# A change to a kernel

A Trainium2 kernel in raw Bass. Each change is traced through the code before it is run; then its result is given, and at the end why.

## The inputs

From the reference program:

~~~python
D_MODEL = 1024
BATCH = 1
SEQ = 512
DEPTH = 1
MEM_LEN = 256
RET_HEADS = 4
RET_HEAD_DIM = 128
RET_WIDTH = RET_HEADS * RET_HEAD_DIM
DIFF_HEADS = 4
DIFF_HALF_DIM = 64
DIFF_V_DIM = 2 * DIFF_HALF_DIM
DIFF_WIDTH = DIFF_HEADS * DIFF_V_DIM
MIX_WIDTH = RET_WIDTH + DIFF_WIDTH
IN_COLS = 4 * RET_WIDTH + 3 * DIFF_WIDTH
MEM_HEADS = 4
MEM_HEAD_DIM = D_MODEL // MEM_HEADS
D_FF = 2816
CHUNK = 128
Q_BLOCK = 128
EPS = 1e-6
NEG_BIG = -1e30
NEG_INF = -1e30
BIG = 1e30
NSA_HEADS = 16
NSA_GROUPS = 4
NSA_HPG = NSA_HEADS // NSA_GROUPS
NSA_DH = 64
NSA_SCALE = NSA_DH ** -0.5
CMP_BLOCK = 32
CMP_STRIDE = 16
CMP_HIDDEN = 128
SEL_BLOCK = 64
SEL_TOPK = 16
N_LOCAL_FORCED = 2
WINDOW = 512
SEL_QBLOCK = 32
WIN_QBLOCK = 128
ML_HEADS = 4
ML_DH = 128
ML_CHUNK = 64
CONV_WIDTH = 4
MEM_DH = 128
MEM_SCALE = MEM_DH ** -0.5
D_FF_2 = -(-8 * D_MODEL // (3 * 256)) * 256
N_BRANCH = 3
NSA_Q = NSA_HEADS * NSA_DH
NSA_KV = NSA_GROUPS * NSA_DH
ML_W = ML_HEADS * ML_DH
def setup_inputs(seed=0):
    out = dict(first_inputs(seed))
    for name, value in second_inputs(seed + 1).items():
        if name != "x":
            out[name + "_2"] = value
    return out
def setup_inputs(seed=0):
    import zlib
    import numpy as np
    out = dict(_drawn_inputs(seed))
    spreads = {}
    factors = {'norm_ffn1': 3.304,
     'ret_norm': 5.545,
     'diff_q_norm': 4.184,
     'diff_k_norm': 4.155,
     'diff_norm': 3.497,
     'norm_mem_q': 8.0,
     'norm_mem_kv': 8.0,
     'mem_q_norm': 8.0,
     'mem_k_norm': 8.0,
     'norm_ffn2': 6.054,
     'cmp_pe_k_2': 64.0,
     'ml_conv_b_2': 28.545,
     'g_mem_2': 5.377,
     'cmp_w1_k_2': 5.018,
     'cmp_w2_k_2': 5.064,
     'cmp_pe_v_2': 8.0,
     'ml_head_g_2': 8.0}
    for name, (base, spread) in spreads.items():
        noise = np.random.default_rng([zlib.crc32(name.encode()), seed]).standard_normal(out[name].shape)
        drawn = base * np.exp(spread * noise) if base else spread * noise
        out[name] = __import__('jax').numpy.asarray(drawn.astype(out[name].dtype))
    for name, factor in factors.items():
        out[name] = (out[name] * factor).astype(out[name].dtype)
    return out
~~~

## The kernel

This version passes the check below. Parts that the changes do not touch are left out, as marked.

~~~python
from contextlib import ExitStack, contextmanager
import numpy as np
import concourse.bass as bass
from concourse import mybir
F32 = mybir.dt.float32
F32R = mybir.dt.float32r
ACT = mybir.ActivationFunctionType
ALU = mybir.AluOpType
AX = mybir.AxisListType
P = 128
D = 1024
T = 512
M = 256
KD = D // P
TT = T // P
MT = M // P
FF = 2816
KF = FF // P
# ... lines 19 to 21 left out
CMP_L, CMP_S, CMP_N = 32, 16, 31
GATE_COLS = 56
# ... lines 24 to 38 left out
K_ID, K_ONE, K_BLK = 0, 128, 256
# ... lines 40 to 42 left out
K_CUM = 1024
K_CADD = 1536
# ... lines 45 to 64 left out
MIX = dict(products=36, splits=36, highs=36, free0=8, free1=8, free2=7, free3=2, free4=25, free5=25, free6=18, free7=8,
# ... lines 66 to 70 left out
KV1 = dict(products=16, splits=16, highs=16, pieces=2, free0=2, free1=2, free2=2, free3=2, free4=1, free5=1, free6=1, free7=2, sqs=1, rcp=1, rinv=1,
           turned=1, dve=2)
# ... lines 73 to 78 left out
NSA = dict(products=16, splits=16, highs=16, free0=7, free1=9, free2=9, qkhighs=3 * GROUPS, free3=STEPS + 1, free4=STEPS + 1,
           free5=STEPS, free6=STEPS + 1, free7=2 * GROUPS, twins=GROUPS, cscores=GROUPS, cmps=GROUPS, cexps=GROUPS,
           cprobs=GROUPS, cturned=GROUPS, scores=2 * STEPS, exps=2 * STEPS, probs=2 * STEPS, turned=2 * STEPS, outs=8,
# ... lines 82 to 94 left out
def panels_finished(s):
    made = 3 * 24 + sum(sum(woven_records(a)) for a in range(5, s))
# ... lines 97 to 103 stand in the diff
KV2 = dict(products=8, free2=1, free6=1, free4=1, free5=1)
MEM2 = dict(products=4, splits=4, highs=4, free0=2, free1=2, scores=8, free4=4, free5=4, negmax=8, dve=16, probs=8,
            turned=8, free6=8, outs=4, free7=4)
CAT = dict(hhis=16, hlos=16)
MERGE = dict(products=6, splits=6, highs=6, free0=3, free1=3, dve=2)
STREAM = [
    (KF // 2, FFN_UP, [8] * 4), (1, FFN_DOWN, [k for k in CHUNKS for _ in range(KD)]),
    (1, KV1, [8] * 16), (1, MIX, [8] * 36), (1, MEMA, [8] * 16),
# ... lines 112 to 126 left out
    def at(self, name, more=0):
        value = self.base.get(name, 0) + more
        if self.turn is not None and self.events.get(name, 0):
            value = self.turn * self.events[name] + value
        return value
# ... lines 132 to 144 left out
def build(nc, xT, memT, mem2T, par, con, tab, headtab, w8, w7, w4, gatew, cmpw1, cmpw2, outT):
    with ExitStack() as ctx:
        def sb(name, *shape):
            return ctx.enter_context(nc.sbuf_tensor(name, [P, *shape], F32))
        def sbr(name, *shape):
            return ctx.enter_context(nc.sbuf_tensor(name, [P, *shape], F32R))
        def sem(name):
            return ctx.enter_context(nc.semaphore(name))
        bank = [ctx.enter_context(nc.psum_tensor(f"bank{b}", [P, 512], F32)) for b in range(8)]
        x = sb("x", KD, T)
        hhi, hlo = sbr("hhi", KD, T), sbr("hlo", KD, T)
        def twofold(name, *shape):
            with nc.sbuf_tensor(name + "_r", [P, *shape], F32R) as rounded:
                pass
            return sb(name, *shape), rounded
        hid, hid_r = twofold("hid", KF, T)
        with nc.sbuf_tensor("bigr", [P, KD, T], F32R) as bigr:
            pass
        big = sb("big", KD * T)
        memh, memh_r = twofold("memh", KD, M)
        slot = [sb(f"slot{s}", KD, P) for s in range(RING)]
        slot += [hid[:, t:t + 2, :].rearrange("p a (b c) -> p (a b) c", c=P) for t in (16, 20)]
        parts = [sbr(f"parts{s}", 2, KD, P) for s in range(2)]
# ... lines 168 to 174 stand in the diff
        rinv = sb("rinv", T)
        silu, silu_r = twofold("silu", 3, T)
        qs, qs_r = twofold("qs", 2, T)
        ks, ks_r = twofold("ks", 2, T)
        vs, vs_r = twofold("vs", T)
        PT, PT_r = twofold("PT", TT, T)
        sc = sb("sc", 2, T)
        ex = sb("ex", 3, T)
        lanes = sb("lanes", 64)
# ... lines 184 to 190 stand in the diff
        stores = [(bigr[:, 0:4, :], bigr[:, 4:8, :]), (hhi, hlo)]
        w1c = big[:, :].rearrange("p (l h) -> p l h", l=CMP_L)
        sq = sc
        xp = silu[:, :, :].rearrange("p a t -> p (a t)")[:, 0:2 * (T + 3)].rearrange("p (c t) -> p c t", c=2)
        h32 = hid[:, 8:16, :]
# ... lines 196 to 203 left out
        kc_both = hid_r[:, 15, 0:GROUPS * 64].rearrange("p (g a) -> p g a", g=GROUPS)
        kc_parts = kc_both.rearrange("p g (a b) -> p g a b", a=2)[:, :, :, 0:CMP_N]
        hidk = hid[:, 13, 0:GROUPS * CMP_N]
        hidv = hid[:, 14, :].rearrange("p (g a b) -> p g a b", g=GROUPS, a=4)
# ... lines 208 to 213 stand in the diff
        km = big8[:, 4:8, :]
        vm = memh[:, :, :].rearrange("p k m -> p (k m)").rearrange("p (t c) -> p t c", t=MT)
# ... lines 216 to 223 left out
        quarter = tables_r[:, 0:2 * TT * P].rearrange("p (c k n) -> p c k n", c=2, k=TT)
        memory_parts = (hid_r[:, 16:20, :].rearrange("p (c a) (b n) -> p c (a b) n", c=2, n=P), parts[0], parts[1])
        mem_high, mem_low = (hid_r[:, 4 * c:4 * c + 4, :].rearrange("p a (b m) -> p (a b) m", b=2) for c in range(2))
        merge_parts = (parts[0], parts[1], parts[0], quarter, parts[1], quarter)
        cross_high, cross_low = hid_r[:, 8:16, :], hid_r[:, 0:8, :]
        cross_parts = {10: bigr[:, 0:4, :].rearrange("p (c a) (b n) -> p c (a b) n", c=2, n=P),
                       11: hid_r[:, 16:20, :].rearrange("p (c a) (b n) -> p c (a b) n", c=2, n=P)}
# ... lines 231 to 239 left out
        ident, ones, blocks64 = consts[:, K_ID:K_ID + P], consts[:, K_ONE:K_ONE + P], consts[:, K_BLK:K_BLK + P]
# ... lines 241 to 251 left out
        q_heads = ((qs_r[:, 0, :], qs_r[:, 1, :], vs_r[:, :], hid_r[:, 6, :]),
                   (silu_r[:, 2, :], hid_r[:, 14, :], hid_r[:, 21, :], hid_r[:, 7, :]))
# ... lines 254 to 257 left out
        gain = sb("gain", KD)
        warm = sb("warm", 16)
        least_square = sb("least_square", HEADS, TT)
        sum_square = sb("sum_square", TT)
        x_loaded = [sem(f"x{k}_loaded") for k in range(4)]
        params_loaded = sem("params_loaded")
        consts_loaded = sem("consts_loaded")
# ... lines 265 to 270 stand in the diff
        strips = sem("head_strip_loaded")
        twins = sem("key_twins_copied")
        decays = sem("decay_strip_loaded")
        stored = sem("stored")
        free = [sem(f"bank{b}_free") for b in range(8)]
        products = sem("panel_products")
        stats = sem("sums_over_partitions")
        scores = sem("scores_made")
        turned = sem("probs_turned")
        outs = sem("attention_out")
# ... lines 281 to 289 left out
        h32s = sem("h_tiles")
# ... lines 291 to 293 left out
        probs = sem("probabilities")
# ... lines 295 to 304 left out
        dves = sem("vector_steps")
# ... lines 306 to 311 left out
        acts = sem("scalar_steps")
# ... lines 313 to 316 left out
        mspreads = sem("gate_maxima_spread")
# ... lines 318 to 321 left out
        msteps = sem("memory_square_steps")
        gscaled = sem("gates_scaled_by_the_norm")
        longer = sem("first_half_of_a_longer_panel_split")
# ... lines 325 to 330 stand in the diff
            n = Counts()
            panel = {8: 0, 7: 0, 4: 0}
            source = {8: w8, 7: w7, 4: w4}
            before = RING
            for phase, (turns, events, ktiles) in enumerate(STREAM):
# ... lines 336 to 338 left out
                if events is KV1:
                    for p in range(16):
# ... lines 341 to 344 left out
                        for h in range(2):
                            part = src[6 * h + w:6 * h + w + 2].rearrange("b p k c -> p b (k c)")
                            dst = slot[p % RING][:, 4 * h:4 * h + 4, :].rearrange("p (b k) c -> p b (k c)", b=2)
                            sp.dma_start(dst, part).then_inc(loaded[p % RING], 16)
# ... lines 349 to 451 left out
        def _(pool):
# ... lines 453 to 457 left out
            def add_square(k, parity, width=T):
                pool.wait_ge(squares, n.at("squares", k + 1))
                pool.wait_ge(sums, n.at("sums", k))
                pool.tensor_tensor(ssum[:, 0:width], ssum[:, 0:width], sq[:, parity, 0:width],
                                   ALU.add).then_inc(sums, 1)
# ... lines 463 to 467 left out
            def split(nth, j, product=None, kt=KD, load=1, halves=False, pieces=1, pair=None):
# ... lines 469 to 473 left out
                if product != "act":
                    pool.tensor_tensor(high, w, nought.unsqueeze(2).to_broadcast([P, KD, P]), ALU.add).then_inc(highs, 1)
                pool.wait_ge(highs, n.at("highs", nth + 1))
                if halves:
                    pool.tensor_tensor(low[:, 0:4, :], w[:, 0:4, :], high[:, 0:4, :].bitcast(F32),
                                       ALU.subtract).then_inc(longer, 1)
# ... lines 480 to 486 left out
                pool.tensor_tensor(low, w, high.bitcast(F32), ALU.subtract).then_inc(splits, 1)
# ... lines 488 to 497 left out
            def ffn_split(nth, made):
                high, low = (parts[nth][:, c, :, :] for c in range(2))
                pool.wait_ge(highs, made + nth + 1)
                pool.tensor_tensor(low, slot[nth][:, :, :], high.bitcast(F32), ALU.subtract).then_inc(splits, 1)
# ... lines 502 to 530 left out
            def memory_split(p, base):
                high, low = (memory_parts[p % 3][:, c, :, :] for c in range(2))
                pool.wait_ge(highs, base + p + 1)
                pool.tensor_tensor(low, slot[p % RING][:, :, :], high.bitcast(F32), ALU.subtract).then_inc(splits, 1)
            ffn(True, memory_split)
            n.past(NORM)
            for p in range(1, 16):
# ... lines 538 to 543 stand in the diff
                pool.tensor_tensor(mix_low[k], hid[:, k, :], mix_high[k].bitcast(F32), ALU.subtract).then_inc(plows, 1)
            split(30, 30 % RING, "act", pair=third)
            clear_sum(0)
# ... lines 547 to 553 left out
            n.past(MIX)
# ... lines 555 to 557 left out
            for a in range(3):
                pool.wait_ge(hhis, n.at("hhis", a + 4))
                pool.tensor_tensor(cross_low[:, a + 3, :], hid[:, a + 3, :], cross_high[:, a + 3, :].bitcast(F32),
                                   ALU.subtract).then_inc(plows, 1)
# ... lines 562 to 573 left out
            n.past(MEMA)
            n.past(RAW)
            ffn(True)
# ... lines 577 to 582 stand in the diff
                split(j, j, j - 1 if j >= 2 else -KV2["products"])
            n.past(CMP)
            for p in range(16):
                split(p, p % RING, p - 1, load=1 + p // RING, pieces=2)
            probs_made = n.at("probs", NSA["probs"])
            n.past(NSA)
            for p in range(16):
                if p == 2:
                    pool.wait_ge(probs, probs_made)
# ... lines 592 to 597 left out
            with n.turns(pool, KD, MERGE):
                for q in range(6):
# ... lines 600 to 602 left out
                    pool.tensor_tensor(low, slot[q][:, 0:kt, :], high.bitcast(F32), ALU.subtract).then_inc(splits, 1)
# ... lines 604 to 609 left out
            for k in range(TAIL):
                pool.wait_ge(dves, n.at("dve", k + 1))
                pool.tensor_tensor(x[:, k, :], x[:, k, :], big8[:, k, :], ALU.add).then_inc(xs, 1)
        @block.tensor
        def _(pe):
# ... lines 615 to 671 left out
            def norm_columns(summed=None, emptied_at=None):
# ... lines 673 to 676 left out
                pe.wait_ge(free[3], n.at("free3") if emptied_at is None else emptied_at)
# ... lines 678 to 700 left out
                    tile_columns(k, events.get("free3", 0))
# ... lines 702 to 1135 left out
            def turn_pair(h, pair):
                pe.wait_ge(probs, n.at("probs", 2 * h + pair + 1))
# ... lines 1138 to 1142 left out
                mm.then_inc(turned, 1)
            def memory_out(h, c):
# ... lines 1145 to 1150 left out
                mm.then_inc(outs, 1)
# ... lines 1152 to 1286 left out
            def group_product(g):
                emptied(g % 2, g // 2)
                h_panel(g, bank[g % 2][:, :], ready=None if g else n.at("hlos"))
# ... lines 1290 to 1295 stand in the diff
                                       ident[0:4, 0:4], start=True, stop=True)
# ... lines 1297 to 1308 stand in the diff
            emptied(2)
            for t in range(TT):
                mm = pe.matmul(bank[2][:, t * GATE_COLS:(t + 1) * GATE_COLS], gate_rows[:, t * P:(t + 1) * P],
                               ident[0:GATE_COLS, 0:GATE_COLS], start=True, stop=True)
            mm.then_inc(gates_made, 1)
            group_product(2)
# ... lines 1315 to 1330 stand in the diff
            n.past(GATES)
            def sparse_panel(c, a, b, ahead={}):
                at = PANEL_BANK[c]
                p, out = c if c < 3 else c + 4, bank[at][:, :]
                high, low = (parts[p % 2][:, part, :, :] for part in range(2))
# ... lines 1336 to 1338 left out
                for m in range(a, b):
                    k = m // 2 if m < 16 else m - 16
                    mm = pe.matmul(out, (low if m < 16 and m % 2 else high)[:, k, :], (hhi if m < 16 else hlo)[:, k, :],
# ... lines 1342 to 1366 left out
            mm.then_inc(turned, 1)
# ... lines 1368 to 1429 left out
            def turn_sparse(s):
                pe.wait_ge(probs, n.at("probs", 2 * s + 2))
                for odd in range(2):
# ... lines 1433 to 1436 left out
                    mm.then_inc(turned, 1)
            def sparse_out(c):
# ... lines 1439 to 1453 left out
                if br == 1:
                    mm.then_inc(outs, 1)
# ... lines 1456 to 1486 left out
            pe.wait_ge(acts, n.at("acts"))
            def gated_panel(c, a, b):
# ... lines 1489 to 1493 left out
                for m in range(a, b):
                    k = m // 2 if m < 16 else m - 16
                    mm = pe.matmul(out, (low if m < 16 and m % 2 else high)[:, k, :], (hhi if m < 16 else hlo)[:, k, :],
# ... lines 1497 to 1499 left out
            def gated_values(q):
                high, low = (parts[(2 + q) % 2][:, part, :, :] for part in range(2))
                pe.wait_ge(splits, n.at("splits", 2 + q + 1))
                for m in range(24):
# ... lines 1504 to 1507 left out
                    mm = pe.matmul(out, (hhi if m < 16 else hlo)[:, 2 * q + j, t * P:(t + 1) * P],
                                   (low if m < 16 and m % 2 else high)[:, j::2, :],
# ... lines 1510 to 1521 stand in the diff
                emptied(4 + j % 2, 1 + 2 * i + j // 2)
                pe.matmul(bank[4 + j % 2][:, 0:T - j * P], ks[:, i % 2, j * P:(j + 1) * P], qs[:, i % 2, j * P:T],
                          start=True, stop=True).then_inc(scores, 1)
            def gated_out(i, j):
# ... lines 1526 to 1536 left out
                if j == TT - 1:
                    mm.then_inc(outs, 1)
# ... lines 1539 to 1599 left out
            def second_out(h):
# ... lines 1601 to 1605 left out
                mm.then_inc(outs, 1)
# ... lines 1607 to 1685 left out
        def _(act):
            n = Counts()
            act.dma_start(params[:, :], par).then_inc(params_loaded, 16)
            act.dma_start(consts[:, :], con).then_inc(consts_loaded, 16)
            for k in range(4):
# ... lines 1691 to 1697 stand in the diff
                    act.wait_ge(sums, n.at("sums", k - 1))
                act.activation(sq[:, parity, 0:source.shape[1]], source, ACT.Square).then_inc(squares, 1)
# ... lines 1700 to 1722 left out
            def copy(out, source, b, scale=1.0):
                act.activation(out, source, ACT.Copy, scale=scale).then_inc(free[b], 1)
            def high_part(nth, j, product, load=1, kt=KD):
# ... lines 1726 to 1728 left out
                act.activation(parts[nth % 2][:, 0, 0:kt, :], slot[j][:, 0:kt, :], ACT.Copy).then_inc(highs, 1)
            def out_product(source, written, count, events, square_of, freed=0, following=False):
# ... lines 1731 to 1733 left out
                for k in range(KD):
                    act.activation(hhi[:, k, :], source[:, k, :], ACT.Copy).then_inc(hhis, 1)
# ... lines 1736 to 1739 left out
                if following:
# ... lines 1741 to 1743 left out
                    act.activation(parts[0][:, 0, :, :], slot[0][:, :, :], ACT.Copy).then_inc(highs, 1)
# ... lines 1745 to 1753 left out
            def raw_tile(k, g):
                act.activation(hhi[:, k, :], x[:, k, :], ACT.Copy, scale=params[:, g + k:g + k + 1]).then_inc(hhis, 1)
# ... lines 1756 to 1767 left out
            def ffn_up():
# ... lines 1769 to 1777 left out
                for part in EARLY:
# ... lines 1779 to 1783 left out
                    for k in part[1]:
                        act.activation(stores[0][0][:, k, :], hid[:, k, :], ACT.Copy).then_inc(hhis, 1)
# ... lines 1786 to 1798 left out
            def ffn_down(square_of, memory=False, begin=None):
                def hidden_highs(c, since=0, until=None):
                    k0 = sum(CHUNKS[:c])
                    for k in range(since, until or CHUNKS[c]):
                        act.activation(stores[c % 2][0][:, k, :], hid[:, k0 + k, :], ACT.Copy).then_inc(hhis, 1)
# ... lines 1804 to 1806 left out
                for q in range(2, DOWN):
# ... lines 1808 to 1826 left out
                    if q == 3 * KD and begin is not None:
                        act.wait_ge(hlos, n.at("hlos", sum(CHUNKS[:2])))
                        act.wait_ge(mems, n.at("mems"))
                        act.activation(mem_high, memh[:, :, :], ACT.Copy).then_inc(mem_highs, 1)
# ... lines 1831 to 1841 left out
            def memory_high(p, done, made, more=0):
# ... lines 1843 to 1846 left out
                act.activation(memory_parts[p % 3][:, 0, :, :], slot[p % RING][:, :, :], ACT.Copy).then_inc(highs, 1)
# ... lines 1848 to 1857 left out
            def place_turned(k, i, blocks):
                act.wait_ge(turned, n.at("turned", k + 1))
# ... lines 1860 to 1885 left out
            for k in range(KD):
                act.wait_ge(h32s, n.at("h32s", k + 1))
                act.activation(hhi[:, k, :], h32[:, k, :], ACT.Copy).then_inc(hhis, 1)
# ... lines 1889 to 1943 left out
            def high_tile(k, high=hhi):
                act.activation(high[:, k, :], hid[:, k, :], ACT.Copy).then_inc(hhis, 1)
            def mixed_tile(k):
                act.activation(mix_high[k], hid[:, k, :], ACT.Copy).then_inc(hhis, 1)
# ... lines 1948 to 1960 left out
            for i in range(HEADS):
                q, k, rq, rk, rg = range(8 + 5 * i, 13 + 5 * i)
                if i >= 1:
# ... lines 1964 to 1967 left out
                    act.wait_ge(outs, n.at("outs", 2 * (i - 1) + 1))
# ... lines 1969 to 1974 left out
                if i >= 1:
                    act.wait_ge(outs, n.at("outs", 2 * (i - 1) + 2))
# ... lines 1977 to 2012 left out
            act.wait_ge(outs, n.at("outs", 2 * i + 1))
            head_squares(NORM_D[i], 7, hid[:, i + HEADS, :], dn_gain)
            act.wait_ge(outs, n.at("outs", 2 * i + 2))
# ... lines 2016 to 2019 left out
            act.activation(third[:, 0, :, :], slot[30 % RING][:, :, :], ACT.Copy).then_inc(highs, 1)
# ... lines 2021 to 2041 left out
            act.activation(third[:, 0, :, :], slot[38 % RING][:, :, :], ACT.Copy).then_inc(highs, 1)
# ... lines 2043 to 2061 left out
            def place_pair(h, pair):
                act.wait_ge(turned, n.at("turned", 2 * h + pair + 1))
                copy(PT[:, 2 * (h % 2):2 * (h % 2) + 2, pair * M:(pair + 1) * M],
                     bank[6][:, :].rearrange("p (j n) -> p j n", j=MT), 6)
            def place_out(h, c):
                act.wait_ge(outs, n.at("outs", 2 * h + c + 1))
# ... lines 2068 to 2072 left out
            for h in range(HEADS):
# ... lines 2074 to 2090 left out
                if last:
                    for p in (10, 11):
                        act.wait_ge(loaded[p % RING], 16 * n.at(f"loads{p % RING}", 1 + p // RING))
                        act.activation(cross_parts[p][:, 0, :, :], slot[p % RING][:, :, :], ACT.Copy).then_inc(highs, 1)
# ... lines 2095 to 2103 left out
            for c in range(2):
                act.wait_ge(outs, n.at("outs", 7 + c))
                act.activation(cross_high[:, 6 + c, :], bank[(7, 2)[c]][:, :], ACT.Copy).then_inc(hhis, 1)
# ... lines 2107 to 2120 left out
            for rows_to in range(2):
                half = slice(64 * rows_to, 64 * rows_to + 64)
                act.dma_start(w1k[half, :, :], cmpw1[0:64, rows_to:CMP_L:2, :]).then_inc(cmp_loaded, 16)
                act.dma_start(w1v[half, :, :], cmpw1[64:P, 1 - rows_to:CMP_L:2, :]).then_inc(cmp_loaded, 16)
# ... lines 2125 to 2129 left out
            for k in range(KD):
                act.wait_ge(h32s, n.at("h32s", k + 1))
                act.activation(hhi[:, k, :], h32[:, k, :], ACT.Copy).then_inc(hhis, 1)
                if k == 3:
                    act.wait_ge(spreads, n.at("spreads", 2))
# ... lines 2135 to 2140 stand in the diff
                copy(k2[:, 2 * b:2 * b + 2, :], bank[at][:, :].rearrange("p (h m) -> p h m", h=2), at)
            for t in range(MT):
                copy(v2[:, t, :], bank[4 + t][:, :], 4 + t)
            n.past(KV2)
            act.wait_ge(outs, n.at("outs", 1))
            copy(gate_rows, bank[7][0:GATE_COLS, :], 7)
# ... lines 2147 to 2149 left out
            def place_group(g):
                b = g % 2
                act.wait_ge(products, n.at("products", g + 1))
                act.activation(keys2[0:64, g, :, :].rearrange("p r a -> p a r"),
                               bank[b][0:64, :].rearrange("p (a r) -> p a r", r=CMP_S), ACT.Copy)
# ... lines 2155 to 2161 left out
            act.activation(gates[:, :, :], g4[:, :, 0:48], ACT.Sigmoid).then_inc(acts, 1)
            act.wait_ge(free[2], n.at("free2", 1))
            act.activation(lf[:, 3, :, :], ifp[:, :, 4:8], ACT.Abs).then_inc(acts, 1)
            act.wait_ge(acts, 2)
            act.activation(lf[:, 3, :, :], lf[:, 3, :, :], ACT.Exp, scale=-1.0).then_inc(acts, 1)
            act.wait_ge(acts, 3)
            act.activation(lf[:, 3, :, :], lf[:, 3, :, :], ACT.Ln, bias=1.0).then_inc(acts, 1)
# ... lines 2169 to 2172 left out
            act.wait_ge(free[3], n.at("free3", 2))
            act.activation(least_square[:, :, :], least_square[:, :, :], ACT.Exp, scale=-2.0).then_inc(acts, 1)
# ... lines 2175 to 2189 left out
            act.activation(pebias[:, 0:1], bank[3][:, bias_at:bias_at + 1], ACT.Copy).then_inc(acts, 1)
            act.wait_ge(acts, n.at("acts", 1))
            act.activation(hidk, bank[3][:, 0:all_n], ACT.Silu, bias=pebias[:, 0:1]).then_inc(free[3], 1)
            act.wait_ge(turned, n.at("turned", 1))
            act.activation(pebias[:, 1:2], bank[6][:, bias_at:bias_at + 1], ACT.Copy).then_inc(acts, 1)
            act.wait_ge(acts, n.at("acts", 2))
# ... lines 2196 to 2201 left out
            act.activation(kc_parts[:, :, 0, :], bank[3][:, 0:all_n].rearrange("p (g b) -> p g b", g=GROUPS),
                           ACT.Copy).then_inc(kc_highs, 1)
# ... lines 2204 to 2209 left out
            def place_sparse(s):
                row = s % 4
                for odd in range(2):
                    act.wait_ge(turned, n.at("turned", 2 * s + odd + 1))
# ... lines 2214 to 2228 left out
            for s in range(STEPS + 3):
# ... lines 2230 to 2246 left out
                if s >= 10 and s % 8 == 3 or s == STEPS + 2:
                    c = (s - 8) // 8
                    act.wait_ge(outs, n.at("outs", c + 1))
# ... lines 2250 to 2272 left out
            def gated_squares(i):
                act.wait_ge(outs, n.at("outs", i + 1))
# ... lines 2275 to 2320 left out
            def second_out(h):
                act.wait_ge(outs, n.at("outs", h + 1))
                copy(hid[:, 12 + h, :], bank[7][:, :], 7)
            def merge_high(q, product, load=1):
# ... lines 2325 to 2327 left out
                act.activation(merge_parts[q][:, 0, 0:kt, :], slot[q][:, 0:kt, :], ACT.Copy).then_inc(highs, 1)
            def branch_high(k):
                act.activation(cat_high[k], hid[:, k, :], ACT.Copy).then_inc(hhis, 1)
# ... lines 2331 to 2400 left out
        def _(dve):
# ... lines 2402 to 2580 left out
            def row_scores(i, row):
                width = (row + 1) * P
                for m in range(2):
                    a = 2 * (row % 2) + m
                    dve.wait_ge(scores, n.at("scores", 12 * i + 2 * row + m + 1))
                    dve.tensor_tensor_reduce(scm[a][:, 0:width], bank[4 + m][:, 0:width], strip[:, T - width:T], 1.0, -3e38,
                                             ALU.add, ALU.max, maxs4[:, a:a + 1]).then_inc(free[4 + m], 1)
# ... lines 2588 to 2591 left out
            def row_difference(i, row):
# ... lines 2593 to 2601 left out
                if 4 * i + row >= 2:
                    dve.wait_ge(turned, n.at("turned", 4 * i + row - 1))
                dve.scalar_tensor_tensor(o_sb[:, row % 2, 0:width], e1, r1, e0, ALU.mult, ALU.add).then_inc(probs, 1)
            def mixed_low(k, nth, count=1):
                dve.wait_ge(hhis, n.at("hhis", nth))
                dve.tensor_tensor(mix_low[k], hid[:, k, :], mix_high[k].bitcast(F32), ALU.subtract).then_inc(hlos, count)
            def low_tile(k, nth, count=1, high=hhi, low=hlo):
                dve.wait_ge(hhis, n.at("hhis", nth))
                dve.tensor_tensor(low[:, k, :], hid[:, k, :], high[:, k, :].bitcast(F32), ALU.subtract).then_inc(hlos, count)
# ... lines 2611 to 2630 left out
            for t in range(TT):
                dve.wait_ge(dves, n.at("dve", 2 + t + 1))
                dve.scalar_tensor_tensor(vr[:, t, :].rearrange("p (h c) -> p h c", h=HEADS),
                                         vsum[:, 4 * t:4 * t + 4].unsqueeze(2).to_broadcast([P, HEADS, P]), -1.0 / P,
                                         bank[t][:, :].rearrange("p (h c) -> p h c", h=HEADS),
                                         ALU.mult, ALU.add).then_inc(free[t], 1)
            dve.wait_ge(free[3], n.at("free3", 2))
# ... lines 2638 to 2680 left out
            for m in range(KD):
                dve.wait_ge(products, n.at("products", 28 + m + 1))
                dve.tensor_tensor(x[:, m, :], bank[(20 + m) % 3][:, :], x[:, m, :], ALU.add).then_inc(xs, 1)
# ... lines 2684 to 2700 left out
            def memory_probs(h, pair):
# ... lines 2702 to 2707 left out
                made.then_inc(probs, 1)
# ... lines 2709 to 2726 left out
            for c in range(2):
                dve.wait_ge(hhis, n.at("hhis", 7 + c))
                b = (7, 2)[c]
                dve.tensor_tensor(cross_low[:, 6 + c, :], bank[b][:, :], cross_high[:, 6 + c, :].bitcast(F32),
                                  ALU.subtract).then_inc(free[b], 1)
            for m in range(KD):
                dve.wait_ge(products, n.at("products", 8 + m + 1))
                dve.tensor_tensor(x[:, m, :], bank[cross_bank[m]][:, :], x[:, m, :], ALU.add).then_inc(xs, 1)
# ... lines 2735 to 2747 left out
            dve.wait_ge(free[3], n.at("free3", 1))
            for k in range(KD + 2):
                if k < KD:
                    scaled(h32[:, k, :], x[:, k, :], gain[:, k:k + 1]).then_inc(h32s, 1)
                if k >= 2:
                    dve.wait_ge(hhis, n.at("hhis", k - 1))
                    dve.tensor_tensor(hlo[:, k - 2, :], h32[:, k - 2, :], hhi[:, k - 2, :].bitcast(F32),
                                      ALU.subtract).then_inc(hlos, 1)
            dve.wait_ge(free[3], n.at("free3", 2))
# ... lines 2757 to 2762 left out
            dve.wait_ge(acts, 1)
            g4 = bank[2][:, 0:TT * GATE_COLS].rearrange("p (t c) -> p t c", t=TT)
            dve.tensor_tensor(ifp[:, :, :], g4[:, :, 48:56],
                              params[:, C_GATEB:C_GATEB + 8].unsqueeze(1).to_broadcast([P, TT, 8]),
                              ALU.add).then_inc(free[2], 1)
            dve.wait_ge(free[2], n.at("free2", 1))
            dve.tensor_scalar(lf[:, 0, :, :], ifp[:, :, 4:8], 0.0, None, ALU.min).then_inc(dves, 1)
            dve.tensor_copy(keys2[0:64, GROUPS, :, 0:2], params[0:64, C_PE:C_PE + CMP_L].rearrange("p (a r) -> p r a", a=2))
            dve.tensor_copy(values2[64:P, GROUPS, :, 0:2],
# ... lines 2772 to 2787 stand in the diff
            n.past(GATES)
            dve.wait_ge(gates_made, 1)
# ... lines 2790 to 2792 left out
            def query_low(c):
                g, pair, b = c // 3, key_or_pair(c), PANEL_BANK[c]
                dve.wait_ge(qkhighs, n.at("qkhighs", c + 1))
                for odd in range(2):
# ... lines 2797 to 2802 left out
                    last = dve.scalar_tensor_tensor(low, bank[b][half, :], scale, high.bitcast(F32), ALU.mult, ALU.subtract)
# ... lines 2804 to 2806 left out
            dve.wait_ge(turned, n.at("turned", 2))
# ... lines 2808 to 2813 left out
            dve.tensor_tensor(kc_parts[:, :, 1, :], bank[3][:, 0:GROUPS * CMP_N].rearrange("p (g b) -> p g b", g=GROUPS),
                              kc_parts[:, :, 0, :].bitcast(F32), ALU.subtract).then_inc(free[3], 1)
            n.past(CMP)
            done[0] = 0
            def compressed_front(g):
                c4 = var[:, :].rearrange("p (t a n) -> p t a n", t=TT, a=4)
                add = tables[:, K_CADD:K_CADD + TT * CMP_N].rearrange("p (t n) -> p t n", t=TT)
# ... lines 2821 to 2828 left out
                for b, c, mask, s_parts in halves:
                    dve.tensor_tensor(c, s_parts[:, :, :, 1, :], c, ALU.add).then_inc(free[b], 1)
                for b, count in zip(CBANKS[g], CFREED[g]):
                    dve.wait_ge(free[b], n.at(f"free{b}", count + 1))
            def compressed_maxima():
                s = step(dve.tensor_reduce(cmx, c16, AX.X, ALU.max))
                dve.wait_ge(dves, n.at("dve", s))
                dve.tensor_tensor(c16, c16, cmx.unsqueeze(2).to_broadcast([P, 16, CMP_N]), ALU.subtract).then_inc(cmps, 1)
# ... lines 2837 to 2843 left out
            def compressed_division(g):
# ... lines 2845 to 2851 left out
                dve.tensor_tensor(pc16, e16, csum.unsqueeze(2).to_broadcast([P, 16, CMP_N]), ALU.mult).then_inc(cprobs, 1)
            def sparse_minima(s):
                width = (s % 4 + 1) * P
                for odd in range(2):
                    b, k = 4 + odd, (2 * s + odd) % 4
                    dve.wait_ge(scores, n.at("scores", 2 * s + odd + 1))
                    dve.tensor_tensor_reduce(scs[k][:, 0:width], bank[b][:, 0:width],
                                             tables[:, K_CAUS + T - width:K_CAUS + T], 1.0, 3e38,
                                             ALU.add, ALU.min, least[:, k:k + 1]).then_inc(free[b], 1)
            def sparse_probs(s):
# ... lines 2862 to 2865 left out
                for odd in range(2):
                    e, gate = exs[a + odd][:, 0:(row + 1) * P], 12 * g + 3 * (2 * pair + odd) + 1 + br
                    dve.tensor_scalar(e, e, rsm[:, a + odd:a + odd + 1], gates[:, row, gate:gate + 1], ALU.mult,
                                      ALU.mult).then_inc(probs, 1)
            dve.wait_ge(zeros_set, 1)
# ... lines 2871 to 2876 stand in the diff
                if s >= 1:
                    sparse_probs(s - 1)
                for c in panels_finished(s - 1):
# ... lines 2880 to 2904 left out
            def gate_exponents(i):
                dve.wait_ge(mspreads, n.at("mspreads", i + 1))
# ... lines 2907 to 2930 left out
            def gated_head(i):
                dve.wait_ge(free[7], n.at("free7", 1 + i + 1))
                dve.wait_ge(spreads, n.at("spreads", i + 1))
                dve.tensor_tensor(hid[:, 8 + i, :], hid[:, 8 + i, :], bank[3][:, :], ALU.mult).then_inc(cats, 1)
            dve.wait_ge(turned, n.at("turned"))
            dve.memset(xp[:, :, 0:3], 0.0).then_inc(pads, 1)
            dve.wait_ge(acts, n.at("acts"))
# ... lines 2938 to 2967 left out
            for k in range(16):
                dve.wait_ge(hhis, n.at("hhis", k + 1))
                dve.tensor_tensor(cat_low[k], hid[:, k, :], cat_high[k].bitcast(F32), ALU.subtract).then_inc(hlos, 1)
            n.past(CAT)
            with n.turns(dve, KD, MERGE) as i:
                for j in range(3):
# ... lines 2974 to 2976 left out
                    if j == 1:
                        dve.wait_ge(free[1], n.at("free1", 2))
                        dve.tensor_tensor(sc[:, 0, :], ex[:, 0, :], ex[:, 1, :], ALU.add).then_inc(dves, 1)
                dve.wait_ge(free[1], n.at("free1", 3))
                dve.wait_ge(dves, n.at("dve", 1))
                dve.tensor_tensor(tile(big8, i), sc[:, 0, :], ex[:, 2, :], ALU.add).then_inc(dves, 1)
            def add_z(z, g, events, ahead, following=None, elsewhere=0):
# ... lines 2984 to 2988 left out
                for k in range(KD + ahead):
# ... lines 2990 to 2993 left out
                    if a >= elsewhere:
# ... lines 2995 to 2997 left out
                        dve.tensor_tensor(x[:, a, :], x[:, a, :], z[:, a, :], ALU.add).then_inc(xs, 1)
# ... lines 2999 to 3038 left out
def kernel(**inputs):
# ... lines 3040 to 3043 left out
    I = {k: _np.asarray(v) for k, v in inputs.items()}
# ... lines 3045 to 3102 left out
    gatew = _np.concatenate([win[:, 2560:2608], win[:, if0:if0 + 8]], 1).reshape(KD, P, 56).transpose(1, 0, 2)
# ... lines 3104 to 3134 left out
~~~

## The check

Each version is built for the chip and then run in the instruction-level simulator with its race detector on. The run must end, and the outputs must be finite and agree with the reference within bounds. A version can fail by a data race, a semaphore race, a deadlock, NaN or inf, wrong values, a read of memory that it has not written, or a refusal by the build. The simulator fills memory that was never written with NaN and refuses most reads of bytes that still belong to an earlier tile.

## Change 1, to the kernel above

~~~diff
--- before.py
+++ after.py
@@ -97,7 +97,7 @@
     return range(made // 24, (made + sum(woven_records(s))) // 24) if s >= 5 else range(0)
 def key_or_pair(c):
     return (0, 1, None)[c] if c < 3 else (None, 0, 1)[c % 3]
-GATES = dict(outs=1, free7=1, gates=1, acts=5, free2=1, dve=4, stats=2, free3=2, turned=1, free6=1)
+GATES = dict(outs=1, free7=1, gates=1, acts=5, free2=1, dve=5, stats=2, free3=2, turned=1, free6=1)
 ML = dict(products=16, splits=16, highs=16, free0=6, free1=6, free4=9, free5=9, free6=1, free7=5, mspreads=4,
           dve=48, exps=16, convs=8, scores=16, outs=4)
 ML_NORM = dict(sqs=4, stats=4, rcp=4, rinv=4, spreads=4, cats=4)
@@ -168,7 +168,9 @@
         params = sb("params", NPAR)
         consts = sb("consts", K_BASE)
         tables, tables_r = twofold("tables", NTAB)
-        gate_w = sb("gate_w", KD, GATE_COLS)
+        gate_w, gate_low = twofold("gate_w", KD, GATE_COLS)
+        gate_high = sbr("gate_high", KD, GATE_COLS)
+        selectors = sbr("selectors", 4)
         w2 = sb("w2", P + 64)
         ssum = sb("ssum", T)
         var, var_r = twofold("var", T)
@@ -184,7 +186,7 @@
         hp = sb("hp", 16)
         gates = sb("gates", TT, 48)
         ifp = sb("ifp", TT, 8)
-        lf = sb("lf", 4, TT, 4)
+        lf, lf_r = twofold("lf", 4, TT, 4)
         acol = sb("acol", HEADS, TT)
         o_sb, o_r = twofold("o_sb", 2, T)
         big8 = big[:, :].rearrange("p (k t) -> p k t", k=KD)
@@ -208,6 +210,7 @@
         gate_rows = hid[0:GATE_COLS, 17, :]
         vb_all = hid[:, 16:18, :].rearrange("p a (b c) -> p (a b) c", c=2 * P)
         rows = hid[:, 18:22, :]
+        row_parts = (hid_r[0:4, 18, :], hid_r[0:4, 20, :])
         PTr = hid[:, 8:12, :]
         vd = hid[:, 12:16, :]
         vr = big8[:, 0:4, :]
@@ -265,6 +268,7 @@
         tables_loaded = sem("tables_loaded")
         mem_loaded = sem("mem_loaded")
         cmp_loaded = sem("cmp_loaded")
+        gate_loaded = sem("gate_weights_loaded")
         shifted = sem("shifted_rows_copied")
         bias_rows = sem("position_rows_placed")
         loaded = [sem(f"slot{s}_loaded") for s in range(SLOTS)]
@@ -325,6 +329,9 @@
         gsquares = sem("squares_with_gain")
         gsums = sem("sums_with_gain")
         zeros_set = sem("zeros_set")
+        gate_highs = sem("gate_weights_high_parts")
+        gate_lows = sem("gate_weights_low_parts")
+        row_splits = sem("maxima_rows_split")
         block = ctx.enter_context(nc.Block())
         @block.sync
         def _(sp):
@@ -538,6 +545,8 @@
                 memory_split(p, n.at("highs"))
             n.past(KV1)
             for p in range(30):
+                if p == 28:
+                    pool.wait_ge(probs, n.at("probs", MIX["probs"]))
                 split(p, p % RING, "act" if 10 <= p < 28 else p - 2 if p < 2 else p - 1, load=1 + p // RING, pieces=2 if p >= 8 else 1)
             for a, k in enumerate(LATE[3:]):
                 pool.wait_ge(hhis, n.at("hhis", LATE.index(k) + 1))
@@ -577,6 +586,8 @@
             n.past(PRE2)
             pool.wait_ge(stats, n.at("stats"))
             pool.memset(ssum[:, :], 0.0).then_inc(zeros_set, 1)
+            pool.wait_ge(gate_highs, 1)
+            pool.tensor_tensor(gate_low[:, :, :], gate_w[:, :, :], gate_high[:, :, :].bitcast(F32), ALU.subtract).then_inc(gate_lows, 1)
             n.past(KV2)
             n.past(GATES)
             for j in range(4):
@@ -1290,6 +1301,7 @@
             def gate_columns():
                 emptied(6, 1)
                 emptied(3, 1)
+                pe.wait_ge(dves, n.at("dve", 5))
                 for t in range(TT):
                     for r in (0, 2):
                         mm = pe.matmul(bank[3][:, 8 * r + 4 * t:8 * r + 4 * t + 4], rows[0:4, r, t * P:(t + 1) * P],
@@ -1297,12 +1309,14 @@
                 mm.then_inc(stats, 1)
             pe.wait_ge(tables_loaded, 16)
             pe.wait_ge(params_loaded, 16)
-            pe.wait_ge(cmp_loaded, 96)
+            pe.wait_ge(cmp_loaded, 80)
             group_product(0)
-            pe.wait_ge(h32s, n.at("h32s"))
+            pe.wait_ge(gate_lows, 1)
             emptied(7)
-            for k in range(KD):
-                mm = pe.matmul(bank[7][0:GATE_COLS, :], gate_w[:, k, :], h32[:, k, :], start=(k == 0), stop=(k == KD - 1))
+            for m in range(24):
+                k = m // 2 if m < 16 else m - 16
+                mm = pe.matmul(bank[7][0:GATE_COLS, :], (gate_low if m < 16 and m % 2 else gate_high)[:, k, :],
+                               (hhi if m < 16 else hlo)[:, k, :], start=(m == 0), stop=(m == 23))
             mm.then_inc(outs, 1)
             group_product(1)
             emptied(7, 1)
@@ -1315,16 +1329,14 @@
             pe.wait_ge(dves, n.at("dve", 3))
             emptied(3)
             for t in range(TT):
-                mm = pe.matmul(bank[3][0:4, t * P:T], lf[:, 1, t, :], tables[:, K_CUM:K_CUM + T - t * P],
-                               start=(t == 0), stop=(t == TT - 1))
+                for part in (2, 0):
+                    mm = pe.matmul(bank[3][0:4, t * P:T], lf_r[:, part, t, :],
+                                   tables_r[:, K_CUM:K_CUM + T - t * P],
+                                   start=(t == 0 and part == 2), stop=(t == TT - 1 and part == 0))
             mm.then_inc(stats, 1)
             emptied(6)
             for t in range(TT):
-                pe.matmul(bank[6][0:4, t * P:T], lf[:, 2, t, :], tables[:, K_CUM:K_CUM + T - t * P],
-                          start=(t == 0), stop=False)
-            for t in range(TT):
-                mm = pe.matmul(bank[6][0:4, t * P:(t + 1) * P], ifp[:, t, 0:4], ident, start=False,
-                               stop=(t == TT - 1))
+                mm = pe.matmul(bank[6][0:4, t * P:(t + 1) * P], ifp[:, t, 0:4], ident, start=True, stop=True)
             mm.then_inc(turned, 1)
             emptied(1, 1)
             h_panel(3, bank[1][:, :], between=gate_columns)
@@ -1510,12 +1522,15 @@
                                    start=(q == 0 and m < 16 and m % 4 == 0), stop=(q == 3 and m >= 16 and j == 1))
                 mm.then_inc(products, 1)
             def spread_maxima(i):
-                if i == 0:
+                if i >= 1:
+                    pe.wait_ge(dves, n.at("dve", 12 * i - 8))
+                else:
                     emptied(2)
-                else:
-                    pe.wait_ge(dves, n.at("dve", 12 * i - 8))
-                pe.matmul(bank[2][:, :], ident[0:4, i:i + 1].to_broadcast([4, P]), rows[0:4, 1, :], start=True,
-                          stop=True).then_inc(mspreads, 1)
+                    pe.wait_ge(row_splits, 2)
+                for part in range(2):
+                    mm = pe.matmul(bank[2][:, :], selectors[0:4, i:i + 1].to_broadcast([4, P]), row_parts[part],
+                                   start=(part == 0), stop=(part == 1))
+                mm.then_inc(mspreads, 1)
             def gated_scores(i, j):
                 if j == 0:
                     pe.wait_ge(convs, n.at("convs", 2 * i + 2))
@@ -1691,7 +1706,7 @@
                 act.dma_start(x[:, 2 * k:2 * k + 2, :], xT[:, 2 * k:2 * k + 2, :]).then_inc(x_loaded[k], 16)
             act.dma_start(memh[:, :, :], memT).then_inc(mem_loaded, 16)
             act.dma_start(tables[:, :], tab).then_inc(tables_loaded, 16)
-            act.dma_start(gate_w[:, :, :], gatew).then_inc(cmp_loaded, 16)
+            act.dma_start(gate_w[:, :, :], gatew).then_inc(gate_loaded, 16)
             act.dma_start(w2[:, :], cmpw2).then_inc(cmp_loaded, 16)
             def square(k, parity, source):
                 if k >= 2 or n.base.get("sums", 0):
@@ -2135,6 +2150,11 @@
                     copy(var[:, :], bank[3][:, :], 3)
             n.past(DOUBLE)
             n.past(PRE2)
+            act.wait_ge(gate_loaded, 16)
+            act.wait_ge(tables_loaded, 16)
+            act.activation(tables_r[:, K_CUM:K_CUM + T], tables[:, K_CUM:K_CUM + T], ACT.Copy)
+            act.activation(selectors[0:4, :], ident[0:4, 0:4], ACT.Copy)
+            act.activation(gate_high[:, :, :], gate_w[:, :, :], ACT.Copy).then_inc(gate_highs, 1)
             act.wait_ge(products, n.at("products", 8))
             for b in range(2):
                 at = (2, 6)[b]
@@ -2772,16 +2792,20 @@
                             params[64:P, C_PE:C_PE + CMP_L].rearrange("p (a r) -> p r a", a=2)).then_inc(bias_rows, 1)
             dve.wait_ge(dves, n.at("dve", 1))
             dve.wait_ge(acts, 4)
-            dve.tensor_tensor(lf[:, 1, :, :], lf[:, 0, :, :], lf[:, 3, :, :], ALU.subtract).then_inc(dves, 1)
-            dve.tensor_tensor(lf[:, 2, :, :], lf[:, 3, :, :], lf[:, 0, :, :], ALU.subtract).then_inc(dves, 1)
+            dve.tensor_tensor(lf[:, 1, :, :], lf[:, 0, :, :], lf[:, 3, :, :], ALU.subtract)
+            dve.tensor_tensor(lf_r[:, 2, :, :], lf[:, 0, :, :], lf[:, 3, :, :], ALU.subtract).then_inc(dves, 1)
+            dve.wait_ge(dves, n.at("dve", 2))
+            dve.tensor_tensor(lf_r[:, 0, :, :], lf[:, 1, :, :], lf_r[:, 2, :, :].bitcast(F32), ALU.subtract).then_inc(dves, 1)
+            dve.wait_ge(stats, n.at("stats", 1))
             dve.wait_ge(turned, n.at("turned", 1))
-            dve.tensor_copy(rows[0:4, 0, :], bank[6][0:4, :]).then_inc(free[6], 1)
+            dve.tensor_copy(rows[0:4, 2, :], bank[3][0:4, :]).then_inc(free[3], 1)
+            dve.wait_ge(free[3], n.at("free3", 1))
+            dve.tensor_tensor(rows[0:4, 0, :], bank[6][0:4, :], rows[0:4, 2, :], ALU.subtract).then_inc(free[6], 1)
             dve.wait_ge(free[6], n.at("free6", 1))
             dve.tensor_tensor_scan(rows[0:4, 1, :], rows[0:4, 0, :], rows[0:4, 0, :], 0.0, ALU.max,
                                    ALU.max).then_inc(dves, 1)
             dve.wait_ge(dves, n.at("dve", 4))
-            dve.wait_ge(stats, n.at("stats", 1))
-            dve.tensor_tensor(rows[0:4, 2, :], bank[3][0:4, :], rows[0:4, 1, :], ALU.add).then_inc(free[3], 1)
+            dve.tensor_tensor(rows[0:4, 2, :], rows[0:4, 2, :], rows[0:4, 1, :], ALU.add).then_inc(dves, 1)
             dve.wait_ge(stats, n.at("stats", 2))
             dve.tensor_copy(acol[:, :, :], bank[3][:, 0:16].rearrange("p (t h) -> p h t", t=TT))
             dve.tensor_copy(least_square[:, :, :], bank[3][:, 16:32].rearrange("p (t h) -> p h t", t=TT)).then_inc(free[3], 1)
@@ -2871,6 +2895,9 @@
             query_low(1)
             query_low(2)
             compressed_front(0)
+            dve.tensor_copy(row_parts[0], rows[0:4, 1, :]).then_inc(row_splits, 1)
+            dve.wait_ge(row_splits, 1)
+            dve.tensor_tensor(row_parts[1], rows[0:4, 1, :], row_parts[0].bitcast(F32), ALU.subtract).then_inc(row_splits, 1)
             for s in range(STEPS + 1):
                 if s < STEPS:
                     sparse_minima(s)
~~~

### Trace

1. The diff, hunk by hunk.
   - `GATES`: `dve` goes 4 to 5.
   - Buffers: `gate_w` becomes a twofold with `gate_low`; `gate_high` and `selectors` are new F32R tensors; `lf` gains the view `lf_r`; `row_parts` views hid tiles 18 and 20.
   - Semaphores: `gate_loaded`, `gate_highs`, `gate_lows`, `row_splits`.
   - Pool: a `probs` wait before MIX panel 28, and the gate low split.
   - PE: a `dve` 5 wait in `gate_columns`; `cmp_loaded` 96 to 80; 24 gate products in bank 7; split decay sums in bank 3; plain transposes in bank 6; two products per spread in bank 2.
   - ACT: the gate DMA moves to its own semaphore; rounding of the `K_CUM` columns, `selectors` and `gate_high`.
   - DVE: the rewritten `lf` and `rows` chain, and the row split after `compressed_front(0)`.

2. `dve` count. The increments in order are `lf[:, 0]` 1, `lf_r[:, 2]` 2, `lf_r[:, 0]` 3, the scan 4, and the add into `rows[0:4, 2, :]` 5. That equals `dve=5`. The PE wait for 3 covers the high and low parts, and the PE wait for 5 covers rows 0, 1 and 2. Counts for later phases start from the right base.

3. Does writing `lf_r[:, 0]` over `lf[:, 0]` destroy an operand early? Its readers are the two subtractions into slots 1 and 2. The second carries the increment to 2, and the low subtraction waits for 2. The first has no increment but stands ahead in the queue; the Trainium skill calls the VectorE queue strict FIFO. The low part reads slots 1 and 2, not slot 0. ACT's slot 3 is covered by the `acts` 4 wait. The values are high = round(f) and low = f − high, so their sum is f.

4. Bank 3 accumulation. Trips run t=0 part 2, t=0 part 0, t=1 part 2, up to t=3 part 0. Only the first has `start`, and it covers columns 0:512. The t=1 products add into 128:512 and the t=3 products into 384:512, inside the first range. Bank 3 now holds the cumulative F.

5. Bank 6. Each of four transposes has `start=True` on columns t*128:(t+1)*128. Does a later start spoil an earlier block? The Trainium skill on PSUM says the flag clears bits and not data, and no later matmul accumulates there. The four blocks survive and hold the input gate i.

6. Rows. Before, bank 6 held i − F. Now row 2 = F, row 0 = bank 6 − row 2, row 1 is the running maximum of row 0, and row 2 becomes F plus row 1. The algebra is the same. The waits are `stats` 1 and `turned` 1, then `free3` 1 before row 2 is read, `free6` 1 before the scan, and `dve` 4 before the last add. `free3` still gets two increments, the second after `acol` and `least_square`. `gate_columns` may refill bank 3 after the first, since F has been copied out by then.

7. Is there a cycle at the `dve` 5 wait? `gate_columns` is passed to `h_panel(3, ...)`, after PE has issued the `stats` 1 and `turned` 1 producers. DVE step 5 needs only those, and `stats` 2 comes afterwards on both engines. It closes.

8. Gate weights. The DMA raises `gate_loaded` to 16; ACT waits for it, writes `gate_high` and raises `gate_highs`. Pool waits for that and writes `gate_low` onto the bytes of `gate_w`, element for element in place, then raises `gate_lows`. ACT's read of `gate_w` ended before its increment. PE waits for `gate_lows`. All bytes of both parts are written before PE reads them.

9. Gate products. m=0 is high×hhi k=0, m=1 low×hhi k=0, m=15 low×hhi k=7, m=16 high×hlo k=0, m=23 high×hlo k=7. `group_product(0)` first waits for all of `hlos`, which also covers `hhi`. The removed `h32s` wait went with the removed read of `h32`. Only low×low is dropped, a tiny term.

10. `cmp_loaded`. The remaining increments are `w2` once and two pairs of `cmpw1` loads, five DMAs, so 80. PE's 80 is the full total. Any other waiter would be in left-out lines.

11. The `K_CUM` columns 1024:1536 are rounded in place. ACT waits for `tables_loaded`. `quarter` covers only columns 0:1024, so it does not meet them. PE reads them after `gate_lows`, which follows `gate_highs`, whose instruction stands behind this copy on ACT's FIFO queue. The same chain covers `selectors`, written on partitions 0:4 and read there. Its source `ident` was loaded at the start; ACT's wait for `consts_loaded` is not in the printed lines, but PE work that ACT has awaited uses the constants. No other printed line reads `K_CUM`.

12. Row split. `row_parts[0]` is tile 18 and `row_parts[1]` is tile 20, the old rows 0 and 2. Can `gate_columns` still be reading them? DVE waited for `stats` 2, raised by its last matmul, long before. The source is row 1, tile 19, which is not overwritten; the second instruction waits for `row_splits` 1. PE waits for 2.

13. Do tiles 18 and 20 get other contents during NSA or ML? The extra slots cover 16:18 and 20:22, `memory_parts` covers 16:20, and `q_heads` includes tile 21. Because tile 21 holds queries through NSA, the extra slot over 20:22 cannot be loaded then. `vb_all` stops at 17. Cat tiles are 0 to 15. Some views are left out, so this stays the least certain place, but no printed line collides.

14. `spread_maxima`. For i=0 it waits for `free2` and `row_splits` 2. For i=1 it waits for `dve` 4, for i=3 `dve` 28, as before. The two matmuls have start then stop, and one increment follows, so `mspreads` still counts four. Both operands are F32R, and a one-hot row is exact under rounding.

15. Pool's wait at p=28: could the last probabilities need split 28? Head 3 uses panels 23 to 27, whose splits Pool issued earlier. The products counted as 28+m are the output panels added into `x`. The PE order between head 3 and panel 28 is in left-out lines, as is the `probs` entry of `MIX`, which `row_difference` increments. Nothing printed makes a cycle.

16. Space grows by 1792 bytes plus the small `selectors` per partition; the total cannot be formed from the printed lines. New operands are legal by kind: Pool touches only SBUF, and DVE reads at most one PSUM tensor per instruction.

17. No fault was reached. The riskiest new access is PE reading tiles 18 and 20 across NSA. It is closed by the `stats` 2 wait before the writes and by `row_splits` 2 before the reads, with left-out tenants as residual doubt. The forecast is a pass.

Verdict before the run: it passes the check (chance of passing: 82 in 100).

### Result

The version passed the check.

## Why change 1 passed

A near version failed with a semaphore race:

~~~text
SemaphoreRace: Activation (I-11385) waits for semaphore $108 cmp_loaded >= 48, which can be met by Activation (I-11357) (incremented it to 48) and also by Activation (I-11360) (incremented it to 96): on hardware the wait may pass after either.
~~~

From that version to this one:

~~~diff
--- before.py
+++ after.py
@@ -269,4 +269,5 @@
         mem_loaded = sem("mem_loaded")
         cmp_loaded = sem("cmp_loaded")
+        gate_loaded = sem("gate_weights_loaded")
         shifted = sem("shifted_rows_copied")
         bias_rows = sem("position_rows_placed")
@@ -1309,5 +1310,5 @@
             pe.wait_ge(tables_loaded, 16)
             pe.wait_ge(params_loaded, 16)
-            pe.wait_ge(cmp_loaded, 96)
+            pe.wait_ge(cmp_loaded, 80)
             group_product(0)
             pe.wait_ge(gate_lows, 1)
@@ -1706,5 +1707,5 @@
             act.dma_start(memh[:, :, :], memT).then_inc(mem_loaded, 16)
             act.dma_start(tables[:, :], tab).then_inc(tables_loaded, 16)
-            act.dma_start(gate_w[:, :, :], gatew).then_inc(cmp_loaded, 16)
+            act.dma_start(gate_w[:, :, :], gatew).then_inc(gate_loaded, 16)
             act.dma_start(w2[:, :], cmpw2).then_inc(cmp_loaded, 16)
             def square(k, parity, source):
@@ -2150,5 +2151,5 @@
             n.past(DOUBLE)
             n.past(PRE2)
-            act.wait_ge(cmp_loaded, 48)
+            act.wait_ge(gate_loaded, 16)
             act.wait_ge(tables_loaded, 16)
             act.activation(tables_r[:, K_CUM:K_CUM + T], tables[:, K_CUM:K_CUM + T], ACT.Copy)
~~~

The easiest break was the count that tells ACT the gate weights are in SBUF. In the near version `gate_w`, `w2` and the four `cmpw1` loads all raised `cmp_loaded` by 16, six DMAs for 96, and ACT waited with `act.wait_ge(cmp_loaded, 48)` before rounding `gate_w`.

The message says 48 can be met by the increment that made it 48 (I-11357) and also by the one that made it 96 (I-11360). By count these are likely the first and the last `cmpw1` load, since the gate and `w2` loads give 32 and the four `cmpw1` loads then make 48, 64, 80 and 96. Here an intermediate total does not say which DMAs have landed: on top of the 32, either of the two loads that the message names could supply the 16 that make 48.

The rule is the message's; the Trainium skill's DMA page supports it, since completion is not FIFO per issuing engine.

Here `.then_inc(gate_loaded, 16)` is the only printed increment of that semaphore, so `act.wait_ge(gate_loaded, 16)` has one meaning. `cmp_loaded` keeps five DMAs, and PE's `pe.wait_ge(cmp_loaded, 80)` asks for the full total. Behaviour on a chip is not run.

The trace in hindsight. Steps 8 and 10 decided it: one DMA behind `gate_loaded` at 16, and 5 × 16 = 80 for `cmp_loaded`. Both recount correctly, though neither step said that a partial total on a shared semaphore is what would race.

Step 10 left other `cmp_loaded` waiters to left-out lines. Step 11 inferred that the constants were loaded, step 13 that the slot over tiles 20:22 stays unloaded during NSA, and step 15 that PE's order makes no cycle; each rested on left-out lines. The pass settles those doubts, and the unformed space total of step 16, for the build and the simulator.

To carry over. When a wait is added for one of several DMAs that share a semaphore and can be in flight together, list every increment of it: unless each increment left out of the count is ordered after the wait or after the counted increments, only the full total names what has landed, so a partial need then wants its own semaphore, and the old full-total waits must be recounted.
